# A change to a kernel

A Trainium2 kernel in Tile. Each change is traced through the code before it is run; then its result is given, and at the end why.

## The inputs

From the reference program:

~~~python
D_MODEL = 1024
BATCH = 1
SEQ = 1024
DEPTH = 1
D_CONV = D_MODEL
CONV_WIDTH = 3
HEAD_DIM = 64
HEADS_PER_GROUP = 8
DILATED_GROUPS = ((128, 1), (512, 4), (2048, 16))
N_ATTN_HEADS = HEADS_PER_GROUP * len(DILATED_GROUPS)
D_ATTN = N_ATTN_HEADS * HEAD_DIM
D_ATTN_OUT = HEADS_PER_GROUP * HEAD_DIM
BLOCK = 128
ROT_DIM = HEAD_DIM // 4
ROPE_THETA = 500000.0
PEER_HEADS = 8
PEER_N_KEYS = 128
PEER_N_EXPERTS = PEER_N_KEYS * PEER_N_KEYS
PEER_TOPK = 16
PEER_D_HALF = 128
PEER_D_QUERY = 2 * PEER_D_HALF
PEER_CHUNK = 128
RMS_EPS = 1e-6
kernel_name = "hybrid_gatedconv_dilatedattn_peer"
_drawn_inputs = setup_inputs
def setup_inputs(seed: int = 0) -> dict:
    key = jax.random.key(seed)
    ks = jax.random.split(key, 16)
    f32 = jnp.float32
    d_in = 3 * D_CONV + 3 * D_ATTN + 2 * D_MODEL
    x = jax.random.normal(ks[0], (BATCH, SEQ, D_MODEL), f32)
    offset = jax.random.randint(ks[1], (BATCH, 1), 0, 1024, dtype=jnp.int32)
    positions = (offset + jnp.arange(SEQ, dtype=jnp.int32)[None, :]).astype(jnp.int32)
    norm_mix = 1.0 + 0.01 * jax.random.normal(ks[2], (DEPTH, D_MODEL), f32)
    w_in = jax.random.normal(ks[3], (DEPTH, D_MODEL, d_in), f32) * D_MODEL ** -0.5
    conv_w = jax.random.normal(ks[4], (DEPTH, CONV_WIDTH, D_CONV), f32) * CONV_WIDTH ** -0.5
    w_conv_out = jax.random.normal(ks[5], (DEPTH, D_CONV, D_MODEL), f32) * D_CONV ** -0.5
    w_attn_out = jax.random.normal(ks[6], (DEPTH, D_ATTN_OUT, D_MODEL), f32) * D_ATTN_OUT ** -0.5
    gate_bias = 0.01 * jax.random.normal(ks[7], (DEPTH, 2, D_MODEL), f32)
    w_out = jax.random.normal(ks[8], (DEPTH, D_MODEL, D_MODEL), f32) * D_MODEL ** -0.5
    norm_ffn = 1.0 + 0.01 * jax.random.normal(ks[9], (DEPTH, D_MODEL), f32)
    peer_w_query = jax.random.normal(ks[10], (DEPTH, D_MODEL, PEER_HEADS * PEER_D_QUERY), f32) * D_MODEL ** -0.5
    peer_sub_keys = jax.random.normal(ks[11], (DEPTH, PEER_HEADS, 2, PEER_N_KEYS, PEER_D_HALF), f32) * PEER_D_HALF ** -0.5
    peer_down = jax.random.normal(ks[12], (DEPTH, PEER_N_EXPERTS, D_MODEL), f32) * D_MODEL ** -0.5
    peer_up = jax.random.normal(ks[13], (DEPTH, PEER_N_EXPERTS, D_MODEL), f32) * PEER_HEADS ** -0.5
    final_norm = 1.0 + 0.01 * jax.random.normal(ks[14], (D_MODEL,), f32)
    return {"x": x, "positions": positions, "norm_mix": norm_mix, "w_in": w_in,
            "conv_w": conv_w, "w_conv_out": w_conv_out, "w_attn_out": w_attn_out,
            "gate_bias": gate_bias, "w_out": w_out, "norm_ffn": norm_ffn,
            "peer_w_query": peer_w_query, "peer_sub_keys": peer_sub_keys,
            "peer_down": peer_down, "peer_up": peer_up, "final_norm": final_norm}
def setup_inputs(seed=0):
    import zlib
    import numpy as np
    out = dict(_drawn_inputs(seed))
    spreads = {}
    factors = {'norm_mix': 8.796,
     'gate_bias': 24.18,
     'norm_ffn': 200.0,
     'final_norm': 188.709,
     'w_attn_out': 4.257}
    for name, (base, spread) in spreads.items():
        noise = np.random.default_rng([zlib.crc32(name.encode()), seed]).standard_normal(out[name].shape)
        drawn = base * np.exp(spread * noise) if base else spread * noise
        out[name] = __import__('jax').numpy.asarray(drawn.astype(out[name].dtype))
    for name, factor in factors.items():
        out[name] = (out[name] * factor).astype(out[name].dtype)
    return out
~~~

## The kernel

This version passes the check below. Parts that the changes do not touch are left out, as marked.

~~~python
from contextlib import ExitStack
import concourse.bass as bass
import concourse.tile as tile
from concourse import mybir
from concourse.masks import make_identity
from concourse._compat import with_exitstack
F32 = mybir.dt.float32
F32R = mybir.dt.float32r
I32 = mybir.dt.int32
U32 = mybir.dt.uint32
AF = mybir.ActivationFunctionType
ALU = mybir.AluOpType
AX = mybir.AxisListType
PSUM = bass.MemoryType.PSUM
P = 128
T = 1024
TH = 512
D = 1024
KD = D // P
EPS = 1e-6
NEG = -1.0e30
LOW = -3.0e38
TWO_PI_1 = 6.28125
TWO_PI_2 = 1.935307179586476925286767e-3
MAGIC = 12582912.0
BIGS = 12
ROWS = 4
TC = 32
NB = 4
PACE_B = 2.6
PACE_D = 1.95
AHEAD = 3
LO_B = 0
LO_D = 2
GATES = 4
UPS = 7
HELD = 6
KVB = 1
FILL = ((0, 0, 0, 0), (1, 1, 1, 1), (1, 1, 1, 1))
@with_exitstack
def hybrid_layer(ctx, tc, x, xT, pos, rotc, norm_mix, w_proj, w_v, conv_w, w_conv_out, w_attn_out,
                 gate_bias, w_out, norm_ffn, w_query, sub_keys, down, down_t, up, final_norm, out):
    nc = tc.nc
    V, S, G, PE = nc.vector, nc.scalar, nc.gpsimd, nc.tensor
    const = ctx.enter_context(tc.tile_pool(name="const", bufs=1))
    m8 = ctx.enter_context(tc.tile_pool(name="m8", bufs=BIGS))
    wp = ctx.enter_context(tc.tile_pool(name="wp", bufs=2))
    gt = ctx.enter_context(tc.tile_pool(name="gt", bufs=ROWS))
    ex = ctx.enter_context(tc.tile_pool(name="ex", bufs=1))
    pj = ctx.enter_context(tc.tile_pool(name="pj", bufs=4, space=PSUM))
    psc = ctx.enter_context(tc.tile_pool(name="psc", bufs=2, space=PSUM))
    ppt = ctx.enter_context(tc.tile_pool(name="ppt", bufs=1, space=PSUM))
    ppv = ctx.enter_context(tc.tile_pool(name="ppv", bufs=1, space=PSUM))
    dram = ctx.enter_context(tc.tile_pool(name="dram", bufs=1, space=bass.MemoryType.DRAM))
    mix = ExitStack()
    w2k = mix.enter_context(tc.tile_pool(name="w2k", bufs=2))
    sm = mix.enter_context(tc.tile_pool(name="sm", bufs=2))
    def big(name):
        return m8.tile([P, 4, TH], F32, tag="big", name=name)
    def bigr(name):
        return m8.tile([P, 4, TH], F32R, tag="big", name=name)
    ident = const.tile([P, P], F32, name="ident")
    make_identity(nc, ident)
    ones = const.tile([P, P], F32, name="ones")
    V.memset(ones, 1.0)
    diff = w2k.tile([P, P], F32, tag="t0", name="diff")
    G.iota(diff, pattern=[[1, P]], base=0, channel_multiplier=-1, allow_small_or_imprecise_dtypes=True)
    band = const.tile([P, 2, P], F32, name="band")
    V.tensor_scalar(band[:, 0], diff, 0.0, NEG, op0=ALU.is_lt, op1=ALU.mult)
    V.tensor_scalar(band[:, 1], diff, 0.0, NEG, op0=ALU.is_gt, op1=ALU.mult)
    di = w2k.tile([P, P], I32, tag="t1", name="di")
    G.iota(di, pattern=[[1, P]], base=P, channel_multiplier=-1)
    V.tensor_scalar(di, di, 3, None, op0=ALU.bitwise_and)
    V.tensor_copy(diff, di)
    comb = const.tile([P, 2, P], F32, name="comb")
    V.tensor_scalar(comb[:, 0], diff, 0.0, NEG, op0=ALU.not_equal, op1=ALU.mult)
    V.tensor_tensor(comb[:, 1], comb[:, 0], band[:, 1], op=ALU.min)
    io16 = const.tile([P, 16], F32, name="io16")
    G.iota(io16, pattern=[[1, 16]], base=0, channel_multiplier=0, allow_small_or_imprecise_dtypes=True)
    sel = const.tile([P, 4, P], F32, name="sel")
    G.iota(sel, pattern=[[-2, 4], [-1, 2], [0, 64]], base=0, channel_multiplier=1,
           allow_small_or_imprecise_dtypes=True)
    V.tensor_scalar(sel, sel, 0.0, None, op0=ALU.is_equal)
    rc = const.tile([P, 2], F32, name="rc")
    nc.sync.dma_start(rc, rotc)
    nmix = const.tile([P, KD], F32, name="nmix")
    nc.sync.dma_start(nmix, norm_mix)
    cw = const.tile([P, KD, 3], F32, name="cw")
    nc.sync.dma_start(cw, conv_w)
    gb = const.tile([P, 2, KD], F32, name="gb")
    nc.sync.dma_start(gb, gate_bias)
    halfpi = const.tile([P, 1], F32, name="halfpi")
    V.memset(halfpi, 1.5707963267948966)
    carry = const.tile([P, KD, 2], F32, name="carry")
    V.memset(carry, 0.0)
    iota = const.tile([P, P], F32, name="iota")
    G.iota(iota, pattern=[[1, P]], base=0, channel_multiplier=0, allow_small_or_imprecise_dtypes=True)
    kprev = sm.tile([P, 4, P], F32, bufs=1, name="kprev")
    vprev = sm.tile([P, TH], F32, bufs=1, name="vprev")
    qpad = [sm.tile([P, 2, TH], F32, tag=f"qpad{j}", bufs=1, name=f"qpad{j}") for j in range(2)]
# ... lines 101 to 103 left out
    kv_d = dram.tile([2, 2, P, 4, TH], F32, name="kv_d")
    h1_d = dram.tile([T, D], F32, name="h1_d")
    u2_d = dram.tile([T, D], F32, name="u2_d")
    y_d = dram.tile([2, KD, P, TH], F32, name="y_d")
    g_d = dram.tile([TH // TC, P, P, TC], F32, name="g_d")
    def row_scale(src):
        g = wp.tile([P, D], F32, tag="raw", name="grow")
        nc.sync.dma_start(g, src.to_broadcast([P, D]))
        return g
    wcount = [0]
    def weights(src, n=8, lo_dve=0):
        raw = wp.tile([P, n, D // n], F32, tag="raw", name="raw")
        nc.sync.dma_start(raw, src)
        hi = wp.tile([P, n, D // n], F32R, tag="hi", name="hi")
        S.copy(hi, raw)
        lo = wp.tile([P, n, D // n], F32R, tag="lo", name="lo")
        wcount[0] += 1
        e = V if lo_dve and wcount[0] % lo_dve == 0 else G
        e.tensor_tensor(lo, raw, hi.bitcast(F32), op=ALU.subtract)
        return hi, lo
    def mm3(ps, l, r, first, last):
        PE.matmul(ps, l[0], r[0], start=first, stop=False)
        PE.matmul(ps, l[0], r[1], start=False, stop=False)
        PE.matmul(ps, l[1], r[0], start=False, stop=last)
    def split(hi, lo, src, eng=None):
        S.copy(hi, src)
        (eng or V).tensor_tensor(lo, src, hi.bitcast(F32), op=ALU.subtract)
    def project(w, act, nk=KD):
        ps = pj.tile([P, TH], F32, tag="pj", name="ps")
        for k in range(nk):
            mm3(ps, (w[0][:, k], w[1][:, k]), (act[0][k // 4][:, k % 4], act[1][k // 4][:, k % 4]),
                k == 0, k == nk - 1)
        return ps
    def rstd_of(y, ss, t1):
        V.tensor_scalar(ss, ss, 1.0 / D, EPS, op0=ALU.mult, op1=ALU.add)
        S.sqrt(t1, ss)
        V.reciprocal(y, t1)
        V.tensor_tensor(t1, y, y, op=ALU.mult)
        V.tensor_tensor(t1, t1, ss, op=ALU.mult)
        V.tensor_scalar(t1, t1, -0.5, 1.5, op0=ALU.mult, op1=ALU.add)
        V.tensor_tensor(y, y, t1, op=ALU.mult)
    def tokrow(tiles, tt):
        return tiles[tt // 2].rearrange("p a b -> p (a b)")[:, (tt % 2) * D:(tt % 2) * D + D]
    result = {}
    def natural(t, g):
        if g == 0:
            return t
        return t.rearrange("p (r i) -> p i r", r=4)
    def token_order(t, g):
        if g == 0:
            return t
        return t.rearrange("p (i r) -> p i r", r=4)
    def prologue(half):
        t0 = half * TH
        xh = [big("xh0"), big("xh1")]
        for a in range(2):
            nc.sync.dma_start(xh[a], xT[:, 4 * a:4 * a + 4, t0:t0 + TH])
        pss = pj.tile([P, TH], F32, tag="pj", name="pss")
        for k in range(KD):
            sq = w2k.tile([P, TH], F32, tag="t0", name="sq")
            S.activation(sq, xh[k // 4][:, k % 4], AF.Square)
            PE.matmul(pss, ones, sq, start=(k == 0), stop=(k == KD - 1))
        rs = w2k.tile([P, TH], F32, tag="Sn", bufs=1, name="rs")
        t1 = w2k.tile([P, TH], F32, tag="t1", name="t1")
        ss = w2k.tile([P, TH], F32, tag="t2", bufs=1, name="ss")
        V.tensor_copy(ss, pss)
        rstd_of(rs, ss, t1)
        uhi, ulo = [bigr("uhi0"), bigr("uhi1")], [bigr("ulo0"), bigr("ulo1")]
        for k in range(KD):
            u = w2k.tile([P, TH], F32, tag="t0", name="u")
            V.scalar_tensor_tensor(u, xh[k // 4][:, k % 4], nmix[:, k:k + 1], rs, op0=ALU.mult, op1=ALU.mult)
            split(uhi[k // 4][:, k % 4], ulo[k // 4][:, k % 4], u)
        U = (uhi, ulo)
        pi = w2k.tile([P, TH], I32, tag="t1", name="pi")
        nc.sync.dma_start(pi, pos[:, t0:t0 + TH].to_broadcast([P, TH]))
        ang = w2k.tile([P, TH], F32, tag="t2", bufs=1, name="ang")
        V.tensor_copy(ang, pi)
        V.tensor_scalar(ang, ang, rc[:, 0:1], None, op0=ALU.mult)
        nn = w2k.tile([P, TH], F32, tag="t1", name="nn")
        V.tensor_scalar(nn, ang, 0.15915494309189535, MAGIC, op0=ALU.mult, op1=ALU.add)
        V.tensor_scalar(nn, nn, MAGIC, None, op0=ALU.subtract)
        V.scalar_tensor_tensor(ang, nn, -TWO_PI_1, ang, op0=ALU.mult, op1=ALU.add)
        V.scalar_tensor_tensor(ang, nn, -TWO_PI_2, ang, op0=ALU.mult, op1=ALU.add)
        V.tensor_scalar(ang, ang, 3.1415925, -3.1415925, op0=ALU.min, op1=ALU.max)
        Sn = w2k.tile([P, TH], F32, tag="Sn", bufs=1, name="Sn")
        S.activation(Sn, ang, AF.Sin)
        V.tensor_scalar(Sn, Sn, rc[:, 1:2], None, op0=ALU.mult)
        ab = w2k.tile([P, TH], F32, tag="t1", name="ab")
        S.activation(ab, ang, AF.Abs)
        Cn = w2k.tile([P, TH], F32, tag="Cn", bufs=1, name="Cn")
        S.activation(Cn, ab, AF.Sin, bias=halfpi, scale=-1.0)
        swap = list(range(8, 16)) + list(range(8)) + list(range(16, 32))
        def rotate(dst, ps, g):
            raw = w2k.tile([P, TH], F32, tag="t0", name="rraw")
            S.copy(raw, ps)
            sw = w2k.tile([P, TH], F32, tag="t1", name="sw")
            V.stream_shuffle(sw, raw, swap)
            G.tensor_tensor(sw, sw, Sn, op=ALU.mult)
            V.tensor_tensor(raw, raw, Cn, op=ALU.mult)
            for r, d in dst:
                V.tensor_tensor(natural(d, g), token_order(raw[r], g), token_order(sw[r], g), op=ALU.add)
        result["in", half] = (U, rotate)
    def mixer(half):
# ... lines 207 to 209 left out
        lo_dve = LO_B if half else 0
        fill = list(range(KD))
        def conv(c):
            pc = project(weights(w_proj[8 + c], lo_dve=lo_dve), U)
            cg = w2k.tile([P, TH], F32, tag="t0", name="cg")
            S.copy(cg, pc)
            px = project(weights(w_proj[16 + c], lo_dve=lo_dve), U)
            xc = w2k.tile([P, TH], F32, tag="t1", name="xc")
            S.copy(xc, px)
            z = w2k.tile([P, TH + 2], F32, tag="t2", bufs=1, name="z")
# ... lines 220 to 222 left out
            cv = w2k.tile([P, TH], F32, tag="t0", name="cv")
# ... lines 224 to 228 left out
            bg = w2k.tile([P, TH], F32, tag="t1", name="bg")
# ... lines 230 to 233 left out
        N = []
        stats = []
        for g in range(3):
# ... lines 237 to 241 left out
            pv4 = [pj.tile([P, TH], F32, tag="pj", name=f"pv{b}") for b in range(4)]
            for k2 in range(4):
                w = weights(w_v[g, k2], 2, lo_dve=lo_dve)
                for kk in range(2):
                    k = 2 * k2 + kk
                    for b in range(4):
                        def tok(u):
                            a = u[k // 4][:, k % 4]
                            if g == 0:
                                return a[:, b * P:b * P + P]
                            return a.rearrange("p (i r) -> p r i", r=4)[:, b]
# ... lines 253 to 258 left out
            nm = sm.tile([P, 4, 8], F32, tag=f"nm{g}", bufs=1, name="nm")
            ll = sm.tile([P, 4, 8], F32, tag=f"ll{g}", bufs=1, name="ll")
            stats.append((nm, ll))
            mask = comb if g == 2 else band
            for hp in range(4):
# ... lines 264 to 267 left out
                if half == 1 and g > 0:
                    kp = sm.tile([P, TH], F32, tag="kp", bufs=KVB, name="kp")
                    vp = sm.tile([P, 4, P], F32, tag="vp", bufs=KVB, name="vp")
                    nc.sync.dma_start(kp, kv_d[g - 1, 0, :, hp])
                    nc.sync.dma_start(vp, kv_d[g - 1, 1, :, :, hp * P:hp * P + P])
                pv = ppv.tile([P, 4, P], F32, tag="pv", name="pv")
                for b2, e in ((0, 0), (0, 1), (2, 0), (2, 1)):
# ... lines 275 to 285 left out
                    sc = psc.tile([P, 2, 2, P], F32, tag="sc", name="sc")
                    pm = w2k.tile([P, 2, 2, P], F32, tag="x0", name="pm")
                    mx = sm.tile([P, 2], F32, tag="mx", bufs=3, name="mx")
                    pt = ppt.tile([P, 2, 2, P], F32, tag="pt", name="pt")
                    pts = w2k.tile([P, 2, 2, P], F32, tag="x1", name="pts")
# ... lines 291 to 329 left out
        for g in range(3):
            pair = []
            for j in range(2):
                ps = psc.tile([P, TH], F32, tag="sc", name="pst")
# ... lines 334 to 343 left out
        V.tensor_tensor(low, rws[0][0], rws[1][0], op=ALU.min)
        V.tensor_tensor(low, low, rws[2][0], op=ALU.min)
        den = rbuf[1][:8, 3]
# ... lines 347 to 359 left out
        for hp in range(4):
            acc = w2k.tile([P, TH], F32, tag="t0", name="oacc")
            for g in range(3):
                pb = psc.tile([P, TH], F32, tag="sc", name="pb")
# ... lines 364 to 366 left out
                else:
                    tt = w2k.tile([P, TH], F32, tag="t1", name="ott")
# ... lines 369 to 380 left out
        Y = (yhi, ylo)
        O = ([ohi], [olo])
        mg = [big("mg0"), big("mg1")]
        for c in range(KD):
            sg = []
            for j in range(2):
                pg = project(weights(w_proj[48 + 8 * j + c], lo_dve=lo_dve), U)
                s1 = w2k.tile([P, TH], F32, tag="t0" if j == 0 else "t1", name="s1")
# ... lines 389 to 392 left out
            ys = w2k.tile([P, TH], F32, tag="x0", name="ys")
            S.copy(ys, py)
            V.tensor_tensor(dst, sg[0], ys, op=ALU.mult)
            raw = wp.tile([P, 4, P], F32, tag="raw", name="rawa")
            nc.sync.dma_start(raw, w_attn_out[c])
            hi = wp.tile([P, 4, P], F32R, tag="hi", name="hia")
            lo = wp.tile([P, 4, P], F32R, tag="lo", name="loa")
            split(hi, lo, raw, G)
            pa = project((hi, lo), O, 4)
            ya = w2k.tile([P, TH], F32, tag="x1", name="ya")
            S.copy(ya, pa)
            V.tensor_tensor(sg[1], sg[1], ya, op=ALU.mult)
            V.tensor_tensor(dst, dst, sg[1], op=ALU.add)
            yield 18.4
        mhi, mlo = [bigr("mhi0"), bigr("mhi1")], [bigr("mlo0"), bigr("mlo1")]
        for k in range(KD):
            split(mhi[k // 4][:, k % 4], mlo[k // 4][:, k % 4], mg[k // 4][:, k % 4])
        h1 = [big("h10"), big("h11")]
        for tt in range(4):
            nc.sync.dma_start(tokrow(h1, tt), x[t0 + tt * P:t0 + tt * P + P])
        for n in range(2):
            po = [pj.tile([P, TH], F32, tag="pj", name=f"po{tt}") for tt in range(4)]
            for k2 in range(4):
                w = weights(w_out[n, k2], 2, lo_dve=lo_dve)
                for kk in range(2):
                    k = 2 * k2 + kk
                    for tt in range(4):
                        ts = slice(tt * P, tt * P + P)
                        mm3(po[tt], (mhi[k // 4][:, k % 4, ts], mlo[k // 4][:, k % 4, ts]),
                            (w[0][:, kk], w[1][:, kk]), k == 0, k == KD - 1)
                yield 5.3
            for tt in range(4):
                d = tokrow(h1, tt)[:, n * TH:n * TH + TH]
                V.tensor_tensor(d, d, po[tt], op=ALU.add)
        u2 = [big("u20"), big("u21")]
        nffn = row_scale(norm_ffn)
        for tt in range(4):
            hrow, urow = tokrow(h1, tt), tokrow(u2, tt)
            st = sm.tile([P, 3], F32, tag="st", name="st")
            S.activation(urow, hrow, AF.Square, accum_out=st[:, 0:1])
            rstd_of(st[:, 1:2], st[:, 0:1], st[:, 2:3])
            V.scalar_tensor_tensor(urow, hrow, st[:, 1:2], nffn, op0=ALU.mult, op1=ALU.mult)
            if half == 0:
                nc.sync.dma_start(h1_d[t0 + tt * P:t0 + tt * P + P], hrow)
                nc.sync.dma_start(u2_d[t0 + tt * P:t0 + tt * P + P], urow)
        vhi, vlo = [bigr("vhi0"), bigr("vhi1")], [bigr("vlo0"), bigr("vlo1")]
        for k in range(KD):
            ps = pj.tile([P, TH], F32, tag="pj", name="pst2")
            for tt in range(4):
                PE.transpose(ps[:, tt * P:tt * P + P], tokrow(u2, tt)[:, k * P:k * P + P], ident)
            split(vhi[k // 4][:, k % 4], vlo[k // 4][:, k % 4], ps)
        U2 = (vhi, vlo)
        yield 4.0
        if half == 0:
            prologue(1)
        s_t = [m8.tile([P, 16, P], F32, tag="big", name=f"s_t{tt}") for tt in range(4)]
        for hc in range(16):
            if hc % 4 == 0:
                sk = w2k.tile([P, 4, P], F32, tag="x0", name="sk")
                nc.sync.dma_start(sk, sub_keys[hc // 4])
            pq = project(weights(w_query[hc], lo_dve=lo_dve), U2)
            qt = w2k.tile([P, TH], F32, tag="x1", name="qt")
            S.copy(qt, pq)
            pk = psc.tile([P, 4, P], F32, tag="sc", name="pk")
            for tt in range(4):
                PE.matmul(pk[:, tt], qt[:, tt * P:tt * P + P], sk[:, hc % 4], start=True, stop=True)
            for tt in range(4):
                S.copy(s_t[tt][:, hc], pk[:, tt])
            yield 6.2
        result[half] = (s_t, h1, U2)
    def choose(s_t, last):
        tv = ex.tile([P, 16, 16], F32, tag="tv", name="tv")
        ti = ex.tile([P, 16, 16], U32, tag="ti", name="ti")
        for hc in range(16):
            sv = s_t[:, hc]
            V.max(tv[:, hc, 0:8], sv)
            V.max_index(ti[:, hc, 0:8], tv[:, hc, 0:8], sv)
            V.match_replace(sv, tv[:, hc, 0:8], sv, LOW)
            V.max(tv[:, hc, 8:16], sv)
            V.max_index(ti[:, hc, 8:16], tv[:, hc, 8:16], sv)
            yield 1.0
        vv = tv.rearrange("p (h c) k -> p h c k", c=2)
        tif = ex.tile([P, 2, 8, 16], F32, tag="tif", name="tif")
        V.tensor_copy(tif, ti.rearrange("p (h c) k -> p c h k", c=2))
        e12 = ex.tile([P, 3, 8, 16], F32, tag="e12", bufs=2, name="e12")
        best = e12[:, 2]
        bp = ex.tile([P, 8, 16], U32, tag="bp", name="bp")
        cand = ex.tile([P, 8, 64], F32, tag="wk", bufs=2, name="cand")
        for p0, a0, na, nb in ((0, 0, 1, 16), (16, 1, 3, 8), (40, 4, 4, 4), (56, 8, 8, 1)):
            V.tensor_tensor(cand[:, :, p0:p0 + na * nb].rearrange("p h (a b) -> p h a b", a=na),
                            vv[:, :, 0, a0:a0 + na, None].to_broadcast([P, 8, na, nb]),
                            vv[:, :, 1, None, 0:nb].to_broadcast([P, 8, na, nb]), op=ALU.add)
        for h in range(8):
            V.max(best[:, h, 0:8], cand[:, h])
            V.max_index(bp[:, h, 0:8], best[:, h, 0:8], cand[:, h])
            V.match_replace(cand[:, h], best[:, h, 0:8], cand[:, h], LOW)
            V.max(best[:, h, 8:16], cand[:, h])
            V.max_index(bp[:, h, 8:16], best[:, h, 8:16], cand[:, h])
            yield 0.8
        dec = ex.tile([P, 4, 8, 16], F32, tag="wk", bufs=2, name="dec")
        sh, pf = dec[:, 0:2].bitcast(U32), dec[:, 2:4]
        V.tensor_scalar(sh[:, 0], bp, 3, None, op0=ALU.logical_shift_right)
        V.tensor_scalar(sh[:, 1], bp, 2, None, op0=ALU.logical_shift_right)
        paf = ex.tile([P, 2, 8, 16], F32, tag="paf", name="paf")
        ra, rb, pp, m = paf[:, 0], paf[:, 1], pf[:, 0], pf[:, 1]
        V.tensor_copy(pp, bp)
        V.tensor_scalar(ra, sh[:, 0], 1.0, 0.0, op0=ALU.subtract, op1=ALU.max)
        V.scalar_tensor_tensor(ra, sh[:, 1], 6.0, ra, op0=ALU.subtract, op1=ALU.max)
        V.scalar_tensor_tensor(ra, pp, 48.0, ra, op0=ALU.subtract, op1=ALU.max)
        V.tensor_scalar(m, ra, 2.0, None, op0=ALU.mult)
        V.scalar_tensor_tensor(m, ra, 1.0, m, op0=ALU.add, op1=ALU.min)
        V.tensor_scalar(m, m, 2.0, None, op0=ALU.mult)
        V.scalar_tensor_tensor(m, ra, 6.0, m, op0=ALU.add, op1=ALU.min)
        V.tensor_scalar(m, m, 4.0, None, op0=ALU.mult)
        V.scalar_tensor_tensor(m, ra, 48.0, m, op0=ALU.add, op1=ALU.min)
        V.tensor_tensor(rb, pp, m, op=ALU.subtract)
        yield 2.4
        for h in range(8):
            wk = ex.tile([P, 2, 16, 16], F32, tag="wk", bufs=2, name="wkq")
            V.tensor_tensor(wk, paf[:, :, h, :, None].to_broadcast([P, 2, 16, 16]),
                            io16[:, None, None, :].to_broadcast([P, 2, 16, 16]), op=ALU.is_equal)
            G.tensor_tensor(wk, wk, tif[:, :, h, None, :].to_broadcast([P, 2, 16, 16]), op=ALU.mult)
            V.tensor_reduce(e12[:, 0:2, h], wk, AX.X, ALU.add)
            yield 1.2
        gs = ex.tile([P, 8], F32, tag="gs", name="gs")
        ge = ex.tile([P, 8, 16], F32, tag="ge", bufs=GATES + 1, name="ge")
        V.tensor_tensor(ge, best, best[:, :, 0:1].to_broadcast([P, 8, 16]), op=ALU.subtract)
        S.activation(ge, ge, AF.Exp)
        V.tensor_reduce(gs, ge, AX.X, ALU.add)
        V.reciprocal(gs, gs)
        V.tensor_tensor(ge, ge, gs[:, :, None].to_broadcast([P, 8, 16]), op=ALU.mult)
        if not last:
            V.scalar_tensor_tensor(e12[:, 2], e12[:, 0], 128.0, e12[:, 1], op0=ALU.mult, op1=ALU.add)
            idx = ex.tile([P, P], I32, tag="idx", bufs=GATES, name="idx")
            V.tensor_copy(idx, e12[:, 2].rearrange("p a b -> p (a b)"))
            result["pick"] = (idx, ge.rearrange("p a b -> p (a b)"))
        else:
            sT = ex.tile([P, 3, P], F32, tag="sT", bufs=1, name="sT")
            for j, src in enumerate((e12[:, 0], e12[:, 1], ge)):
                ps = psc.tile([P, P], F32, tag="sc", name="ps_t")
                PE.transpose(ps, src.rearrange("p a b -> p (a b)"), ident)
                S.copy(sT[:, j], ps)
            result["pick"] = sT
    def finish(acc, r, junk, st):
        nfin = row_scale(final_norm)
        S.activation(junk, acc, AF.Square, accum_out=st[:, 0:1])
        rstd_of(st[:, 1:2], st[:, 0:1], st[:, 2:3])
        V.scalar_tensor_tensor(acc, acc, st[:, 1:2], nfin, op0=ALU.mult, op1=ALU.mult)
        nc.sync.dma_start(out[r], acc)
    def experts():
        s_t = result[0][0]
        yield from choose(s_t[0], False)
        picks = [result["pick"]]
        def ahead():
            for tt in range(1, 4):
                yield from choose(s_t[tt], False)
                picks.append(result["pick"])
        pre = ahead()
        for tt in range(4):
            r = slice(tt * P, tt * P + P)
            idx, gate = picks[tt]
            ut = ex.tile([P, D], F32, tag="ut", name="ut")
            nc.sync.dma_start(ut, u2_d[r])
            acc = ex.tile([P, D], F32, tag="acc", name="acc")
            nc.sync.dma_start(acc, h1_d[r])
            a = ex.tile([P, P], F32, tag="a", name="a")
            for e in range(P):
                row = gt.tile([P, D], F32, tag="row", name="row")
                G.indirect_dma_start(out=row, out_offset=None, in_=down,
                                     in_offset=bass.IndirectOffsetOnAxis(ap=idx[:, e:e + 1], axis=0))
                V.tensor_tensor_reduce(out=row, in0=row, in1=ut, scale=1.0, scalar=0.0, op0=ALU.mult,
                                       op1=ALU.add, accum_out=a[:, e:e + 1])
                yield 1.0
                next(pre, 0)
            S.activation(a, a, AF.Gelu)
            V.tensor_tensor(a, a, gate, op=ALU.mult)
            for e in range(P):
                row = gt.tile([P, D], F32, tag="row", name="rowu")
                G.indirect_dma_start(out=row, out_offset=None, in_=up,
                                     in_offset=bass.IndirectOffsetOnAxis(ap=idx[:, e:e + 1], axis=0))
                V.scalar_tensor_tensor(acc, row, a[:, e:e + 1], acc, op0=ALU.mult, op1=ALU.add)
                yield 1.0
            st = ex.tile([P, 3], F32, tag="st", name="st")
            finish(acc, r, ut, st)
    def dense():
        s_t, h1, U2 = result[1]
        mix.close()
        den = ctx.enter_context(tc.tile_pool(name="den", bufs=2))
        NG = P // NB
        gas = {}
        def hidden(q):
            ga = big("ga")
            for ii in range(NB):
                ps = project(weights(down_t[NB * q + ii], lo_dve=LO_D), U2)
                S.activation(ga[:, ii], ps, AF.Gelu)
                yield 5.3
            gas[q] = ga
        for tt in range(4):
            for _ in choose(s_t[tt], True):
                yield 0.0
            sT = result["pick"]
            for c in range(tt * P // TC, (tt + 1) * P // TC):
                stg = [den.tile([P, 32, TC], F32, tag="stg", bufs=UPS, name="stg") for _ in range(4)]
                for t4 in range(TC // 4):
                    ps = psc.tile([P, 4, P], F32, tag="sc", name="psg")
                    for t in range(4):
                        kk = (c * TC + t4 * 4 + t) % P
                        i1, i2, gv = (sT[:, j, kk:kk + 1] for j in range(3))
                        a = den.tile([P, P], F32, tag="oa", bufs=3, name="oa")
                        V.tensor_scalar(a, iota, i1, gv, op0=ALU.is_equal, op1=ALU.mult)
                        if t % 2 == 0:
                            b = den.tile([P, P], F32, tag="ob", bufs=3, name="ob")
                            S.activation(b, iota, AF.Abs, bias=i2, scale=-1.0)
                            S.activation(b, b, AF.Relu, bias=ones[:, 0:1], scale=-1.0)
                        else:
                            b = den.tile([P, P], F32, tag="oc", bufs=3, name="oc")
                            G.tensor_scalar(b, iota, i2, None, op0=ALU.is_equal)
                        PE.matmul(ps[:, t], b, a, start=True, stop=True)
                    for w in range(4):
                        S.copy(stg[w][:, :, t4 * 4:t4 * 4 + 4],
                               ps[:, :, 32 * w:32 * w + 32].rearrange("p t i -> p i t"))
                    yield 0.9
                for w in range(4):
                    nc.sync.dma_start(g_d[c, :, 32 * w:32 * w + 32], stg[w])
            if tt < AHEAD:
                yield from hidden(tt)
        tc.no_sync_barrier()
        keep = [(psc, "sc"), (psc, "sc"), (ppt, "pt"), (ppv, "pv"), (pj, "pj"), (pj, "pj")][:HELD]
        held = [p.tile([P, TH], F32, tag=t, name=f"held{k}") for k, (p, t) in enumerate(keep)]
        for q in range(NG):
            if q + AHEAD < NG:
                yield from hidden(q + AHEAD)
            gg = m8.tile([P, TH // TC, NB, TC], F32, tag="big", name="gg")
            nc.sync.dma_start(gg, g_d[:, :, NB * q:NB * q + NB].rearrange("c j i t -> j c i t"))
            ga = gas.pop(q)
            hh, hl = bigr("hh"), bigr("hl")
            for ii in range(NB):
                v = ga[:, ii].rearrange("p (c t) -> p c t", t=TC)
                V.tensor_tensor(v, v, gg[:, :, ii], op=ALU.mult)
                split(hh[:, ii], hl[:, ii], ga[:, ii])
            for n in range(2):
                us = []
                for ii in range(NB):
                    raw = wp.tile([P, TH], F32, tag="raw", name="rawu")
                    nc.sync.dma_start(raw, up[(NB * q + ii) * P:(NB * q + ii + 1) * P, n * TH:n * TH + TH])
                    uu = den.tile([P, 2, TH], F32R, tag="stg", bufs=UPS, name="uu")
                    uh, ul = uu[:, 0], uu[:, 1]
                    split(uh, ul, raw, G)
                    us.append((uh, ul))
                for tt in range(4):
                    ts = slice(tt * P, tt * P + P)
                    hold = 4 * (1 - n) + tt
                    stay = hold < HELD
                    ps = held[hold] if stay else pj.tile([P, TH], F32, tag="pj", name="psu")
                    for ii in range(NB):
                        mm3(ps, (hh[:, ii, ts], hl[:, ii, ts]), us[ii], ii == 0 and not (stay and q > 0),
                            ii == NB - 1 and not (stay and q < NG - 1))
                    if not stay or q == NG - 1:
                        d = tokrow(h1, tt)[:, n * TH:n * TH + TH]
                        V.tensor_tensor(d, d, ps, op=ALU.add)
                    yield 2.6
        for tt in range(4):
            st = den.tile([P, 3], F32, tag="st", name="st")
            junk = den.tile([P, D], F32, tag="stg", bufs=UPS, name="junk")
            finish(tokrow(h1, tt), slice(TH + tt * P, TH + tt * P + P), junk, st)
    prologue(0)
    for _ in mixer(0):
        pass
    side = experts()
    due = 0.0
    def main():
        for c in mixer(1):
            yield c / PACE_B
        for c in dense():
            yield c / PACE_D
    for step in main():
        due += step
        while due > 0:
            k = next(side, None)
            if k is None:
                due = -1e9
            else:
                due -= k
    for _ in side:
        pass
def kernel(**inputs):
    import numpy as np
    import concourse.bacc as bacc
    from concourse.bass_utils import run_bass_kernel_spmd
    i = {n: np.asarray(a) for n, a in inputs.items()}
    x = i["x"][0]
    w_in = i["w_in"][0]
    proj = np.concatenate([w_in[:, :6144], w_in[:, 7680:]], axis=1)
    def chunks(w, k):
        return w.reshape(k, P, -1, P).transpose(2, 1, 0, 3)
    def moving(w):
        return w.reshape(4, 2, P, -1, TH).transpose(3, 0, 2, 1, 4)
    inv = np.array([1.0, 500000.0 ** -0.125, 500000.0 ** -0.25, 500000.0 ** -0.375, 500000.0 ** -0.5,
                    500000.0 ** -0.625, 500000.0 ** -0.75, 500000.0 ** -0.875], np.float32)
# ... lines 692 to 697 left out
    arrays = {
# ... lines 699 to 713 left out
        "down": i["peer_down"][0],
        "down_t": i["peer_down"][0].reshape(P, P, KD, P).transpose(0, 3, 2, 1),
        "up": i["peer_up"][0],
        "final_norm": i["final_norm"].reshape(1, D),
    }
    arrays = {f"in_{n}": np.ascontiguousarray(a) for n, a in arrays.items()}
    nc = bacc.Bacc("TRN2", target_bir_lowering=False, num_devices=1)
    args = [nc.dram_tensor(n, a.shape, mybir.dt.from_np(a.dtype), kind="ExternalInput").ap()
            for n, a in arrays.items()]
    out = nc.dram_tensor("out_0", (T, D), F32, kind="ExternalOutput").ap()
# ... lines 724 to 728 left out
~~~

## The check

Each version is built for the chip and then run in the instruction-level simulator with its race detector on. The run must end, and the outputs must be finite and agree with the reference within bounds. A version can fail by a data race, a semaphore race, a deadlock, NaN or inf, wrong values, a read of memory that it has not written, or a refusal by the build. The simulator fills memory that was never written with NaN and refuses most reads of bytes that still belong to an earlier tile. Tile gives a tile its slot at its first write; tiles of one tag take their slots in the order in which the code first writes them, while other ready work may be reordered; a deadlock over slots is found when the kernel is built.

## Change 1, to the kernel above

~~~diff
--- before.py
+++ after.py
@@ -29,9 +29,15 @@
 NB = 4
 PACE_B = 2.6
 PACE_D = 1.95
-AHEAD = 3
+PACE_C = 2.4
+RATE_G = 0.75
+STORED = 16
+AHEAD = 2
+LATE = 3
 LO_B = 0
 LO_D = 2
+LO_C = 4
+ONE_ACT = (0, 1, 2)
 GATES = 4
 UPS = 7
 HELD = 6
@@ -105,6 +111,8 @@
     h1_d = dram.tile([T, D], F32, name="h1_d")
     u2_d = dram.tile([T, D], F32, name="u2_d")
     y_d = dram.tile([2, KD, P, TH], F32, name="y_d")
+    s_d = dram.tile([3, P, 16, P], F32, name="s_d")
+    a_d = dram.tile([STORED, P, NB, TH], F32, name="a_d")
     g_d = dram.tile([TH // TC, P, P, TC], F32, name="g_d")
     def row_scale(src):
         g = wp.tile([P, D], F32, tag="raw", name="grow")
@@ -145,6 +153,7 @@
     def tokrow(tiles, tt):
         return tiles[tt // 2].rearrange("p a b -> p (a b)")[:, (tt % 2) * D:(tt % 2) * D + D]
     result = {}
+    picked = []
     def natural(t, g):
         if g == 0:
             return t
@@ -446,6 +455,7 @@
         if half == 0:
             prologue(1)
         s_t = [m8.tile([P, 16, P], F32, tag="big", name=f"s_t{tt}") for tt in range(4)]
+        first = choose(lambda hc: s_t[0][:, hc], False, picked)
         for hc in range(16):
             if hc % 4 == 0:
                 sk = w2k.tile([P, 4, P], F32, tag="x0", name="sk")
@@ -458,13 +468,29 @@
                 PE.matmul(pk[:, tt], qt[:, tt * P:tt * P + P], sk[:, hc % 4], start=True, stop=True)
             for tt in range(4):
                 S.copy(s_t[tt][:, hc], pk[:, tt])
+            if half == 0:
+                next(first)
             yield 6.2
+        if half == 0:
+            for tt in range(1, 4):
+                nc.sync.dma_start(s_d[tt - 1], s_t[tt])
+            for _ in first:
+                pass
         result[half] = (s_t, h1, U2)
-    def choose(s_t, last):
+    busy = [iter(())]
+    def choose(column, last, picks):
+        def begin():
+            for _ in busy[0]:
+                pass
+            busy[0] = gen
+            yield from gen
+        gen = choosing(column, last, picks)
+        return begin()
+    def choosing(column, last, picks):
         tv = ex.tile([P, 16, 16], F32, tag="tv", name="tv")
         ti = ex.tile([P, 16, 16], U32, tag="ti", name="ti")
         for hc in range(16):
-            sv = s_t[:, hc]
+            sv = column(hc)
             V.max(tv[:, hc, 0:8], sv)
             V.max_index(ti[:, hc, 0:8], tv[:, hc, 0:8], sv)
             V.match_replace(sv, tv[:, hc, 0:8], sv, LOW)
@@ -525,14 +551,14 @@
             V.scalar_tensor_tensor(e12[:, 2], e12[:, 0], 128.0, e12[:, 1], op0=ALU.mult, op1=ALU.add)
             idx = ex.tile([P, P], I32, tag="idx", bufs=GATES, name="idx")
             V.tensor_copy(idx, e12[:, 2].rearrange("p a b -> p (a b)"))
-            result["pick"] = (idx, ge.rearrange("p a b -> p (a b)"))
+            picks.append((idx, ge.rearrange("p a b -> p (a b)")))
         else:
             sT = ex.tile([P, 3, P], F32, tag="sT", bufs=1, name="sT")
             for j, src in enumerate((e12[:, 0], e12[:, 1], ge)):
                 ps = psc.tile([P, P], F32, tag="sc", name="ps_t")
                 PE.transpose(ps, src.rearrange("p a b -> p (a b)"), ident)
                 S.copy(sT[:, j], ps)
-            result["pick"] = sT
+            picks.append(sT)
     def finish(acc, r, junk, st):
         nfin = row_scale(final_norm)
         S.activation(junk, acc, AF.Square, accum_out=st[:, 0:1])
@@ -540,17 +566,21 @@
         V.scalar_tensor_tensor(acc, acc, st[:, 1:2], nfin, op0=ALU.mult, op1=ALU.mult)
         nc.sync.dma_start(out[r], acc)
     def experts():
-        s_t = result[0][0]
-        yield from choose(s_t[0], False)
-        picks = [result["pick"]]
-        def ahead():
-            for tt in range(1, 4):
-                yield from choose(s_t[tt], False)
-                picks.append(result["pick"])
-        pre = ahead()
+        def stored(tt):
+            part = {}
+            def column(hc):
+                if hc % 4 == 0:
+                    part[0] = ex.tile([P, 4, P], F32, tag="sv", bufs=2, name="sv")
+                    nc.sync.dma_start(part[0], s_d[tt - 1, :, hc:hc + 4])
+                return part[0][:, hc % 4]
+            return column
         for tt in range(4):
             r = slice(tt * P, tt * P + P)
-            idx, gate = picks[tt]
+            pre = choose(stored(tt + 1), False, picked) if tt < 3 else iter(())
+            def early(e):
+                if e >= 2 * P - LATE * 34 and (2 * P - e) % LATE == 0:
+                    next(pre, 0)
+            idx, gate = picked[tt]
             ut = ex.tile([P, D], F32, tag="ut", name="ut")
             nc.sync.dma_start(ut, u2_d[r])
             acc = ex.tile([P, D], F32, tag="acc", name="acc")
@@ -563,7 +593,7 @@
                 V.tensor_tensor_reduce(out=row, in0=row, in1=ut, scale=1.0, scalar=0.0, op0=ALU.mult,
                                        op1=ALU.add, accum_out=a[:, e:e + 1])
                 yield 1.0
-                next(pre, 0)
+                early(e)
             S.activation(a, a, AF.Gelu)
             V.tensor_tensor(a, a, gate, op=ALU.mult)
             for e in range(P):
@@ -572,6 +602,9 @@
                                      in_offset=bass.IndirectOffsetOnAxis(ap=idx[:, e:e + 1], axis=0))
                 V.scalar_tensor_tensor(acc, row, a[:, e:e + 1], acc, op0=ALU.mult, op1=ALU.add)
                 yield 1.0
+                early(P + e)
+            for _ in pre:
+                pass
             st = ex.tile([P, 3], F32, tag="st", name="st")
             finish(acc, r, ut, st)
     def dense():
@@ -583,45 +616,74 @@
         def hidden(q):
             ga = big("ga")
             for ii in range(NB):
-                ps = project(weights(down_t[NB * q + ii], lo_dve=LO_D), U2)
+                ps = project(weights(down_t[NB * q + ii], lo_dve=LO_D if q >= STORED else LO_C), U2)
                 S.activation(ga[:, ii], ps, AF.Gelu)
                 yield 5.3
-            gas[q] = ga
-        for tt in range(4):
-            for _ in choose(s_t[tt], True):
-                yield 0.0
-            sT = result["pick"]
-            for c in range(tt * P // TC, (tt + 1) * P // TC):
-                stg = [den.tile([P, 32, TC], F32, tag="stg", bufs=UPS, name="stg") for _ in range(4)]
-                for t4 in range(TC // 4):
-                    ps = psc.tile([P, 4, P], F32, tag="sc", name="psg")
-                    for t in range(4):
-                        kk = (c * TC + t4 * 4 + t) % P
-                        i1, i2, gv = (sT[:, j, kk:kk + 1] for j in range(3))
-                        a = den.tile([P, P], F32, tag="oa", bufs=3, name="oa")
-                        V.tensor_scalar(a, iota, i1, gv, op0=ALU.is_equal, op1=ALU.mult)
-                        if t % 2 == 0:
-                            b = den.tile([P, P], F32, tag="ob", bufs=3, name="ob")
-                            S.activation(b, iota, AF.Abs, bias=i2, scale=-1.0)
-                            S.activation(b, b, AF.Relu, bias=ones[:, 0:1], scale=-1.0)
-                        else:
-                            b = den.tile([P, P], F32, tag="oc", bufs=3, name="oc")
-                            G.tensor_scalar(b, iota, i2, None, op0=ALU.is_equal)
-                        PE.matmul(ps[:, t], b, a, start=True, stop=True)
+            if q < STORED:
+                nc.sync.dma_start(a_d[q], ga)
+            else:
+                gas[q] = ga
+        def fetch(q):
+            ga = gas[q] = big("ga")
+            nc.sync.dma_start(ga, a_d[q])
+        def routes():
+            for tt in range(4):
+                chosen = []
+                yield from choose(lambda hc: s_t[tt][:, hc], True, chosen)
+                sT = chosen[0]
+                for c in range(tt * P // TC, (tt + 1) * P // TC):
+                    stg = [den.tile([P, 32, TC], F32, tag="stg", bufs=UPS, name="stg") for _ in range(4)]
+                    for t4 in range(TC // 4):
+                        ps = psc.tile([P, 4, P], F32, tag="sc", name="psg")
+                        for t in range(4):
+                            kk = (c * TC + t4 * 4 + t) % P
+                            i1, i2, gv = (sT[:, j, kk:kk + 1] for j in range(3))
+                            a = den.tile([P, P], F32, tag="oa", bufs=3, name="oa")
+                            V.tensor_scalar(a, iota, i1, gv, op0=ALU.is_equal, op1=ALU.mult)
+                            if t in ONE_ACT:
+                                b = den.tile([P, P], F32, tag="ob", bufs=3, name="ob")
+                                S.activation(b, iota, AF.Abs, bias=i2, scale=-1.0)
+                                S.activation(b, b, AF.Relu, bias=ones[:, 0:1], scale=-1.0)
+                            else:
+                                b = den.tile([P, P], F32, tag="oc", bufs=3, name="oc")
+                                G.tensor_scalar(b, iota, i2, None, op0=ALU.is_equal)
+                            PE.matmul(ps[:, t], b, a, start=True, stop=True)
+                        for w in range(4):
+                            S.copy(stg[w][:, :, t4 * 4:t4 * 4 + 4],
+                                   ps[:, :, 32 * w:32 * w + 32].rearrange("p t i -> p i t"))
+                        yield 1.1
                     for w in range(4):
-                        S.copy(stg[w][:, :, t4 * 4:t4 * 4 + 4],
-                               ps[:, :, 32 * w:32 * w + 32].rearrange("p t i -> p i t"))
-                    yield 0.9
-                for w in range(4):
-                    nc.sync.dma_start(g_d[c, :, 32 * w:32 * w + 32], stg[w])
-            if tt < AHEAD:
-                yield from hidden(tt)
+                        nc.sync.dma_start(g_d[c, :, 32 * w:32 * w + 32], stg[w])
+        build = routes()
+        debt = 0.0
+        order = []
+        for k in range(max(STORED, NG - STORED)):
+            order += [q for q in (STORED + k,) if q < NG] + [q for q in (k,) if q < STORED]
+        first = [q for q in order[:AHEAD] if q >= STORED]
+        for q in list(range(STORED)) + first:
+            for c in hidden(q):
+                yield c / PACE_C
+                debt += c * RATE_G
+                while debt > 0:
+                    k = next(build, None)
+                    debt = debt - k if k is not None else -1e9
+        for _ in build:
+            yield 0.0
         tc.no_sync_barrier()
+        for q in order[:AHEAD]:
+            if q < STORED:
+                fetch(q)
         keep = [(psc, "sc"), (psc, "sc"), (ppt, "pt"), (ppv, "pv"), (pj, "pj"), (pj, "pj")][:HELD]
         held = [p.tile([P, TH], F32, tag=t, name=f"held{k}") for k, (p, t) in enumerate(keep)]
-        for q in range(NG):
-            if q + AHEAD < NG:
-                yield from hidden(q + AHEAD)
+        for n_q, q in enumerate(order):
+            start, end = n_q == 0, n_q == NG - 1
+            if n_q + AHEAD < NG:
+                nxt = order[n_q + AHEAD]
+                if nxt < STORED:
+                    fetch(nxt)
+                else:
+                    for c in hidden(nxt):
+                        yield c / PACE_D
             gg = m8.tile([P, TH // TC, NB, TC], F32, tag="big", name="gg")
             nc.sync.dma_start(gg, g_d[:, :, NB * q:NB * q + NB].rearrange("c j i t -> j c i t"))
             ga = gas.pop(q)
@@ -645,12 +707,12 @@
                     stay = hold < HELD
                     ps = held[hold] if stay else pj.tile([P, TH], F32, tag="pj", name="psu")
                     for ii in range(NB):
-                        mm3(ps, (hh[:, ii, ts], hl[:, ii, ts]), us[ii], ii == 0 and not (stay and q > 0),
-                            ii == NB - 1 and not (stay and q < NG - 1))
-                    if not stay or q == NG - 1:
+                        mm3(ps, (hh[:, ii, ts], hl[:, ii, ts]), us[ii], ii == 0 and not (stay and not start),
+                            ii == NB - 1 and not (stay and not end))
+                    if not stay or end:
                         d = tokrow(h1, tt)[:, n * TH:n * TH + TH]
                         V.tensor_tensor(d, d, ps, op=ALU.add)
-                    yield 2.6
+                    yield 2.6 / PACE_D
         for tt in range(4):
             st = den.tile([P, 3], F32, tag="st", name="st")
             junk = den.tile([P, D], F32, tag="stg", bufs=UPS, name="junk")
@@ -663,8 +725,7 @@
     def main():
         for c in mixer(1):
             yield c / PACE_B
-        for c in dense():
-            yield c / PACE_D
+        yield from dense()
     for step in main():
         due += step
         while due > 0:
~~~

### Trace

1. The hunks, in order.
- Constants: `PACE_C`, `RATE_G`, `STORED = 16`, `AHEAD` 3 to 2, `LATE = 3`, `LO_C`, `ONE_ACT`. `BIGS`, `ROWS`, `UPS`, `GATES`, `KVB` stay.
- DRAM tiles `s_d` [3,P,16,P] and `a_d` [16,P,4,512].
- List `picked`.
- `mixer`: generator `first` interleaved with the key scores in half 0, and stores of `s_t[1..3]`.
- `choose` becomes a wrapper with `busy` around `choosing(column, last, picks)`. The picks go to lists.
- `experts`: `stored(tt)` loads through a new SBUF tag `sv` in pool `ex`, [P,4,P] F32, `bufs=2`. `early` paces it.
- `dense`: `hidden` spills to `a_d`; `fetch`, `routes` and `order` are new; ACT builds three of four one-hots.
- The accumulation flags use `start` and `end`. Yields are rescaled, and `main` uses `yield from dense()`.

2. `first` in half 0. `choose(lambda hc: s_t[0][:, hc], False, picked)` only builds generators. At hc = 0, `S.copy(s_t[tt][:, hc], pk[:, tt])` is traced, then `next(first)` enters `begin`, drains the empty iterator and runs `column(0)`. At hc = 7 it reads column 7, just copied; at hc = 15 it reads column 15. After 16 calls it stands at the sixteenth `yield 1.0`, and `for _ in first: pass` completes it. `picked` then has one entry. In half 1 `first` is never started, so `busy` is untouched. Reads follow writes throughout.

3. Does the spill save spoiled scores? `match_replace(sv, ..., sv, LOW)` alters only `s_t[0]`, while `s_d[tt - 1]` takes `s_t[1]` to `s_t[3]`. Index 0..2 fits the first dimension, 3. `stored(1)` reads `s_d[0, :, hc:hc + 4]`, with hc = 0, 4, 8, 12. Those bytes are written in mixer(0), before experts, and Tile tracks DRAM tiles. Each `sv` takes 4 columns; hc = 5 uses `part[0][:, 1]`. Closed for values.

4. `busy`: can one generator be entered while it is running? `experts` and `main` alternate; neither calls the other inside `choosing`. If `routes` begins while the expert generator is half way, `for _ in busy[0]` finishes it, and its pick is appended to `picked` by its own argument. The later `yield from gen` ends at once. The reverse case fills `chosen` before `sT = chosen[0]`. The lambda's `tt` in `routes` cannot advance, because `routes` is suspended at that trip. The single slots `tv`, `ti` and `bp` are therefore used by whole choices in turn. Closed.

5. `early`: 2P - 102 = 154, so calls start at e = 154 where (256 - e) % 3 == 0: 154, 157, ..., 253, 34 calls in all. One choice yields 16 + 8 + 1 + 8 = 33 times. The trailing `for _ in pre: pass` closes any rest. At tt = 1, `picked[1]` exists. At tt = 3 `pre` is empty. `idx` has 4 slots for four picks and `ge` has 5 for four picks plus the dense ones. Closed.

6. The `big` slots. While `s_t` (4), `h1` (2) and `U2` (4) live, 10 of 12 are taken. `hidden(0..15)` rotates stored tiles through two slots, each freed by its DMA. `order` = [16, 0, 17, 1, ...], so `first` = [16], and its `ga` stays with one slot over. `routes` uses no `big` tile, and `for _ in build` finishes `s_t`. In the main loop: h1 2, U2 4, current plus two ahead 3, `gg`, `hh`, `hl` 3, total 12. At the first trip gas = {16, 0}, then `hidden(17)`; the last trips fetch nothing beyond n_q + 2 < 32. No cycle over slots.

7. Accumulation. Held banks use start only at `n_q == 0` with ii == 0, stop only at `n_q == 31`. q = 16 is the first group and `start` follows n_q, not q, so the bits are cleared once. `held` covers 2 `psc`, 1 `ppt`, 1 `ppv` and 2 of 4 `pj`; the other two `pj` slots serve `project` and `psu`. `order` covers 0..31 once. `a_d[q]` is written before `fetch(q)`. Addition order changes only rounding.

8. ACT one-hot for t = 0, 1, 2: Relu(1 - |i2 - iota|) is 1 on equality and 0 for other integers. `ob` has 3 slots. GpSimd writes SBUF `oc` only, with no PSUM operand. Legal.

9. Space: does `sv` fit beside what is open? `ex` is opened before `mix` and outlives it, and `experts` runs during mixer(1), so `ex`, `w2k` and `sm` coexist. In bytes per partition, 32-byte padding:
- `const`: 512+512+1024+1024+64+2048+32+32+96+64+32+64+512 = 6016.
- `m8`: 12 x 8192 = 98304.
- `wp`: 3 tags x 2 x 4096 = 24576.
- `gt`: 4 x 4096 = 16384.
- `ex` before: tv, ti, tif 3072; e12 3072; bp 512; wk 4096; paf 1024; gs 32; ge 2560; idx 2048; sT 1536; ut and acc 8192; a 512; st 32 = 26688.
- `w2k`: t0, t1, x0, x1 at 4096 = 16384; t2 (514 floats) 2080; Sn and Cn 4096 = 22560.
- `sm`, printed tags: kprev and vprev 4096; qpad 8192; nm and ll 768; kp and vp 4096; mx 96; st 64 = 17312.
The sum before is 211840. The Trainium skill's SBUF page gives 224 KiB minus the 16 KiB descriptor scratch, about 208 KiB, which is 212992. The old kernel fits with 1152 bytes over, less any `sm` tags in the omitted lines. That agrees with its passing.

10. The change adds `sv`: 4 x 128 x 4 = 2048 bytes, twice, 4096. The new sum is 215936, which is 2944 bytes over 212992. Is anything given back? No tag in `const`, `m8`, `wp`, `gt`, `w2k`, `sm` or `ex` shrinks, and `s_d` and `a_d` take no SBUF. Leaving out `sT`, used only in `dense`, still gives 214400. Omitted lines could only add to the printed tags.

11. The later phase: 176064 for the outer pools plus `den`. stg 7 x 4096 = 28672, oa, ob and oc 4608, st 64 = 33344. Total 209408, which fits. Only the phase with `mix` open overflows.

12. Weighing. The rearranged generators, the DRAM spills, the slots and the bank flags all close. The one item that does not close is the extra 4096 bytes of `sv` in a pool beneath `w2k` and `sm`, where about 1 KiB was free. Allocation takes place at build, before any simulation, so the forecast is a refusal for lack of SBUF space. The remaining doubt is the exact usable limit, which the skill states only approximately, and how the builder reserves pools.

Verdict before the run: the build refuses it (chance of passing: 27 in 100).

### Result

The version was refused by the build.

~~~text
ValueError: Not enough space for pool "sm" with 16.90625 kb per partition, max_allocated=0 in MemoryType.SB. There was 13.875 kb per partition left
  Pool allocated at kernel.py:63
  line 786, in kernel: hybrid_layer(tc, *args, out)
~~~

## Trying a fix

Steps 9 and 10 found this fault. Pool "sm" needs 16.90625 kb, the 17312 bytes of step 9, with 13.875 kb left: 3104 short, beneath the 4096 of `sv`. Tag `wk` already holds two 2048-byte slots, idle while a choice reads `sv`, so `sv` can share it.

~~~diff
--- before.py
+++ after.py
@@ -571,5 +571,5 @@
             def column(hc):
                 if hc % 4 == 0:
-                    part[0] = ex.tile([P, 4, P], F32, tag="sv", bufs=2, name="sv")
+                    part[0] = ex.tile([P, 4, P], F32, tag="wk", bufs=2, name="sv")
                     nc.sync.dma_start(part[0], s_d[tt - 1, :, hc:hc + 4])
                 return part[0][:, hc % 4]
~~~

The patch returns all 4096 bytes, so "sm" finds 18304 against 17312, 992 to spare. The shared tag keeps its size: `sv`, `cand`, `dec` and `wkq` each take 2048 bytes. `busy` keeps choices whole, and each choice ends its `sv` reads before `cand` is written, so two slots rotate without a cycle. The remaining risk is a slot, ordering or race fault in the rearranged phases, which the refused build never reached. Chance of passing: 82 in 100.

The patched version passed the check.

The pass confirms that pool "sm" fits and that no order, slot or race fault lay behind the refusal; the patched version was not run on a chip. The patch cures the fault for the check. It keeps the four-column reload but gives up the separate slots, so reloads and candidate work may wait for each other. `GATES` is another place to save, but 2 instead of 4 would return only 2048 bytes.

## Why change 1 failed

Pools open together share one partition's bytes, and each tag costs its largest tile times `bufs`. The rule comes from the Trainium skill's SBUF page, which limits the bytes of a partition, and from the build, which refuses a pool that exceeds the room left. Before the change, the open pools held no `sv` tag, which left 992 bytes spare. `s_d` and `a_d` are DRAM tiles and take none of that room.

On a chip. The build refuses this version, so no program exists and nothing reaches a chip.

The trace in hindsight. The forecast of a refusal was right, and steps 9 and 10 decided it.

Two totals are off by 160 bytes. Step 9, "fits with 1152 bytes over": the message implies 992. Step 10, "2944 bytes over": it is 3104. The printed code does not show where the 160 go; the approximate 208 KiB limit or an omitted tile in a pool opened before "sm" may account for them. The message gives the room left in this case, not the exact limit.

The refusal tested none of the closings on order, slots and bank flags. The patched version keeps those lines except for the tag of the `sv` tile, and it passed, so they hold for the check in that version. Step 5 counts four `idx` slots for four picks, which is enough; the new schedule prepares only `picked[tt + 1]` while `picked[tt]` is in use.

To carry over. When a change adds or enlarges a tile tag in an SBUF pool, multiply the added bytes per slot by `bufs` and compare with the room left once all the pools open together are placed, in each phase, counting any slots that the new schedule no longer needs or that the new tile can share.
